# A change to a kernel

A Trainium2 kernel in Tile for eight cores. Each change is traced through the code before it is run; then its result is given, and at the end why.

## The inputs

From the reference program:

~~~python
D_MODEL = 2048
BATCH = 1
SEQ = 1024
DEPTH = 1
D_MIX = D_MODEL
D_HGRN = D_MIX // 2
D_GLA = D_MIX - D_HGRN
HGRN_DK = 128
HGRN_HEADS = D_HGRN // HGRN_DK
HGRN_DV = D_HGRN // HGRN_HEADS
GLA_HEADS = 4
GLA_DK_TOTAL = D_GLA // 2
GLA_DK = GLA_DK_TOTAL // GLA_HEADS
GLA_DV = D_GLA // GLA_HEADS
GLA_GATE_RANK = 16
GLA_GATE_TAU = 16.0
PLE_DIM = 256
CHUNK = 64
EPS = 1e-6
IN_SPLITS = [D_HGRN, D_HGRN, D_HGRN, D_HGRN,
             GLA_DK_TOTAL, GLA_DK_TOTAL, D_GLA, D_GLA,
             GLA_GATE_RANK]
D_IN = sum(IN_SPLITS)
kernel_name = "hgrn2_gla_parallel_heads_ple"
_drawn_inputs = setup_float32
def setup_float32(seed: int = 0) -> dict:
    key = jax.random.key(0)
    ks = jax.random.split(key, 16)
    f32 = jnp.float32
    nrm = lambda k, shape, s: (jax.random.normal(k, shape, f32) * s)
    gain = lambda k, shape: 1.0 + 0.02 * jax.random.normal(k, shape, f32)
    return {
        "x": jax.random.normal(ks[0], (BATCH, SEQ, D_MODEL), f32),
        "p": jax.random.normal(ks[1], (DEPTH, BATCH, SEQ, PLE_DIM), f32),
        "norm_mix_w": gain(ks[2], (DEPTH, D_MODEL)),
        "w_in": nrm(ks[3], (DEPTH, D_MODEL, D_IN), D_MODEL ** -0.5),
        "hgrn_lb": nrm(ks[4], (DEPTH + 1, D_HGRN), 0.1),
        "gla_gate_w2": nrm(ks[5], (DEPTH, GLA_GATE_RANK, GLA_DK_TOTAL), GLA_GATE_RANK ** -0.5),
        "gla_gate_b": nrm(ks[6], (DEPTH, GLA_DK_TOTAL), 0.01),
        "hgrn_norm_w": gain(ks[7], (DEPTH, D_HGRN)),
        "gla_norm_w": gain(ks[8], (DEPTH, D_GLA)),
        "w_out": nrm(ks[9], (DEPTH, D_MIX, D_MODEL), D_MIX ** -0.5),
        "ple_proj": nrm(ks[10], (DEPTH, PLE_DIM, D_MODEL), PLE_DIM ** -0.5),
        "ple_norm_w": gain(ks[11], (DEPTH, D_MODEL)),
        "ple_gate_norm_w": gain(ks[12], (DEPTH, D_MODEL)),
        "ple_gate_w": nrm(ks[13], (DEPTH, D_MODEL, D_MODEL), D_MODEL ** -0.5),
        "ple_gate_b": nrm(ks[14], (DEPTH, D_MODEL), 0.01),
        "final_norm_w": gain(ks[15], (D_MODEL,)),
    }
def setup_float32(seed=0):
    import zlib
    import numpy as np
    out = dict(_drawn_inputs(seed))
    spreads = {}
    factors = {'norm_mix_w': 3.28,
     'hgrn_lb': 8.0,
     'gla_gate_b': 30.002,
     'hgrn_norm_w': 86.989,
     'gla_norm_w': 91.462,
     'ple_norm_w': 200.0,
     'ple_gate_norm_w': 64.0,
     'ple_gate_b': 200.0,
     'final_norm_w': 20.712}
    for name, (base, spread) in spreads.items():
        noise = np.random.default_rng([zlib.crc32(name.encode()), seed]).standard_normal(out[name].shape)
        drawn = base * np.exp(spread * noise) if base else spread * noise
        out[name] = __import__('jax').numpy.asarray(drawn.astype(out[name].dtype))
    for name, factor in factors.items():
        out[name] = (out[name] * factor).astype(out[name].dtype)
    return out
def setup_inputs():
    return {k: jnp.asarray(v).astype(jnp.bfloat16) for k, v in setup_float32(0).items()}
~~~

## The kernel

This version passes the check below.

~~~python
from contextlib import ExitStack
import numpy as np
from concourse import bass, mybir
from concourse.libnrt import PhysicalAddress, get_dma_mask_from_physical, logical_to_physical_core_id
from concourse.kernels.custom_comms.operand import DstId, remote_transfer
BF = mybir.dt.bfloat16
F32 = mybir.dt.float32
U16 = mybir.dt.uint16
ACT = mybir.ActivationFunctionType
OP = mybir.AluOpType
AX = mybir.AxisListType
POOL = mybir.EngineType.Pool
SP = mybir.EngineType.SP
DVE = mybir.EngineType.DVE
PEE = mybir.EngineType.PE
RG = [list(range(8))]
D = 2048
KT = 16
EPS = 1e-6
SCALE = 128.0 ** -0.5
LEVELS = (2, 4, 8, 16, 32, 64)
T = 512
def input_shard_spec():
    return {}
def core_of(arm, r):
    pd = logical_to_physical_core_id(arm.logical - arm.logical % 8 + r, arm.node_id_4, trn_type="TRN2")
    return PhysicalAddress.from_phys(pd), get_dma_mask_from_physical(int(arm) % 128, pd)
def level_masks():
    j = np.arange(128)[:, None]
    i = np.arange(128)[None, :]
    ms = [((j // 2 == i // 2) & (j <= i))]
    for m in (2, 4, 8):
        ms.append((j // (2 * m) == i // (2 * m)) & (j % (2 * m) < m) & (i % (2 * m) >= m))
    return np.stack([m.astype(np.float32) for m in ms], 1)
def halves(t, m):
    v = t.rearrange("p (n two m) -> p n two m", two=2, m=m)
    return v[:, :, 0, :], v[:, :, 1, :]
def kernel(tc, ins, outs):
    nc = tc.nc
    V, S, G, PE = nc.vector, nc.scalar, nc.gpsimd, nc.tensor
    x, out, w_in = ins["x"][0], outs[0][0], ins["w_in"][0]
    pid = nc.partition_id()
    half = pid // 4
    hg = pid % 4
    with (
        tc.sbuf_pool(name="big", bufs=1) as big,
        tc.sbuf_pool(name="one", bufs=1) as one,
        tc.sbuf_pool(name="two", bufs=2) as two,
        tc.psum_pool(name="pacc", bufs=3) as pacc,
        tc.psum_pool(name="ptp", bufs=2) as ptp,
        tc.psum_pool(name="psc", bufs=3) as psc,
        ExitStack() as order,
    ):
        def acc(shape=(128, 512), dt=F32):
            return pacc.tile(list(shape), dt, name="acc", tag="acc")
        def tps(shape, dt=BF):
            return ptp.tile(list(shape), dt, name="tp", tag="tp")
        def scb(shape=(128, 4, 128), dt=F32):
            return psc.tile(list(shape), dt, name="sc", tag="sc")
        WH, WG, GAT = 0, 32768, 32768 + 25088
        wf, wq, wi, wz = [big.tile([128, KT, 256], BF, name=f"wh{i}", offset=WH + 8192 * i) for i in range(4)]
        gv = big.tile([128, KT, 272], BF, name="gv", offset=WG)
        gkw = big.tile([128, KT, 128], BF, name="gkw", offset=WG + 8704)
        gqw = big.tile([128, KT, 128], BF, name="gqw", offset=WG + 12800)
        gz = big.tile([128, KT, 256], BF, name="gz", offset=WG + 16896)
        xt = [big.tile([128, D], BF, name=f"xt{i}", offset=GAT + 4096 * i) for i in range(4)]
        xs = [big.tile([128, D], BF, name=f"xs{i}", offset=GAT + 16384 + 4096 * i) for i in range(2)]
        idf = big.tile([128, 128], F32, name="idf", offset=GAT + 24576)
        mkf = big.tile([128, 512], F32, name="mkf", offset=GAT + 25088)
        po = big.tile([128, 4, 256], BF, name="po", offset=GAT + 27136)
        scr = big.tile([128, 1024], BF, name="scr", offset=GAT + 29184)
        UT = GAT + 32768
        uT = big.tile([128, KT, T], BF, name="uT", offset=UT)
        def wload(dst, col, n):
            nc.sync.dma_start(out=dst, in_=w_in[:, bass.ds(col, n)].rearrange("(k p) c -> p k c", p=128))
        def xload(i):
            nc.sync.dma_start(out=xt[i][:], in_=x[bass.ds(half * 512 + i * 128, 128), :])
        ident_d = nc.inline_tensor(np.eye(128, dtype=np.float32), name="ident_f32")
        masks_d = nc.inline_tensor(level_masks().reshape(128, 512), name="masks_f32")
        warm = one.tile([1, 8], F32, name="warm")
        V.memset(warm[:], 0.0)
        S.activation(out=warm[:], in_=warm[:], func=ACT.Silu)
        xload(0)
        nc.scalar.dma_start(out=idf[:], in_=ident_d[:, :])
        rows = one.tile([16, 2, 128], BF, name="rows")
        w2 = one.tile([16, 128], BF, name="w2")
        def row(i, n, ap):
            nc.sync.dma_start(out=rows[i:i + n, 1, :], in_=ap.rearrange("(a p) -> a p", p=128))
        nc.scalar.dma_start(out=rows[:, 0, :], in_=ins["norm_mix_w"][0].rearrange("(a p) -> a p", p=128))
        wload(gv[:, :, 0:256], hg * 256 + 5120, 256)
        nc.sync.dma_start(out=gv[:, :, 256:272], in_=w_in[:, 7168:7184].rearrange("(k p) c -> p k c", p=128))
        xload(1)
        xload(2)
        xload(3)
        wload(wf[:], hg * 256 + 1024, 256)
        for a in range(2):
            row(4 + 2 * a, 2, ins["hgrn_lb"][a, bass.ds(hg * 256, 256)])
        row(8, 2, ins["hgrn_norm_w"][0, bass.ds(hg * 256, 256)])
        row(10, 2, ins["gla_norm_w"][0, bass.ds(hg * 256, 256)])
        row(12, 1, ins["gla_gate_b"][0, bass.ds(hg * 128, 128)])
        row(0, 4, ins["ple_gate_norm_w"][0, bass.ds(hg * 512, 512)])
        nc.sync.dma_start(out=w2[:], in_=ins["gla_gate_w2"][0, :, bass.ds(hg * 128, 128)])
        wload(wq[:], hg * 256, 256)
        wload(gkw[:], hg * 128 + 4608, 128)
        wload(gqw[:], hg * 128 + 4096, 128)
        nc.sync.dma_start(out=mkf[:], in_=masks_d[:, :])
        wload(wi[:], hg * 256 + 2048, 256)
        wload(wz[:], hg * 256 + 3072, 256)
        wload(gz[:], hg * 256 + 6144, 256)
        nc.sync.dma_start(out=po[:], in_=ins["p"][0, 0, bass.ds(half * 512, 512), :].rearrange("(b p) c -> p b c", p=128))
        plw = one.tile([128, 2, 512], BF, name="plw")
        nc.sync.dma_start(out=plw[:], in_=ins["ple_proj"][0, :, bass.ds(hg * 512, 512)].rearrange("(k p) c -> p k c", p=128))
        pnw = one.tile([128, 512], BF, name="pnw")
        nc.sync.dma_start(out=pnw[:], in_=ins["ple_norm_w"][0:1, bass.ds(hg * 512, 512)].to_broadcast((128, 512)))
        mhalf = one.tile([128, 4], F32, name="mhalf")
        G.memset(mhalf[:], -0.5)
        def rsqrt_into(dst, src):
            G.tensor_tensor(out=dst, in0=src, in1=mhalf[:, 0:src.shape[1]], op=OP.pow)
        ident = one.tile([128, 128], BF, name="ident")
        V.tensor_copy(out=ident[:], in_=idf[:])
        prf = one.tile([128, 32], F32, name="prf")
        def params(i, n):
            prp = tps((128, 16))
            PE.transpose(prp[:, 0:n], rows[0:n, i, :], ident[0:n, 0:n])
            V.tensor_copy(out=prf[:, 16 * i:16 * i + n], in_=prp[:, 0:n])
        params(0, 16)
        nmw, pgw, gb1 = prf[:, 0:16], prf[:, 16:20], prf[:, 28:29]
        vH = one.tile([128, 4, 256], BF, name="vH")
        vG = one.tile([128, 4, 256], BF, name="vG")
        sz = one.tile([128, 4, 512], BF, name="sz")
        st = one.tile([128, 4, 4], F32, name="st")
        def token_proj(i, w, c, n):
            ps = acc((128, n))
            for k in range(KT):
                PE.matmul(ps[:], lhsT=uT[:, k, i * 128:(i + 1) * 128], rhs=w[:, k, c:c + n], start=(k == 0), stop=(k == KT - 1))
            return ps
        def make_u(i):
            s_ = st[:, i, :]
            S.activation(out=scr[:], in_=xt[i][:, 0:1024], func=ACT.Square, accum_out=s_[:, 0:1])
            if i == 0:
                V.scalar_tensor_tensor(out=xs[1][:, 0:1024], in0=xt[i][:, 1024:2048], scalar=1.0, in1=xt[i][:, 1024:2048], op0=OP.mult, op1=OP.mult, accum_out=s_[:, 1:2])
            else:
                S.activation(out=scr[:], in_=xt[i][:, 1024:2048], func=ACT.Square, accum_out=s_[:, 1:2])
            V.tensor_add(out=s_[:, 2:3], in0=s_[:, 0:1], in1=s_[:, 1:2])
            V.tensor_scalar(out=s_[:, 2:3], in0=s_[:, 2:3], scalar1=1.0 / D, scalar2=EPS, op0=OP.mult, op1=OP.add)
            rsqrt_into(s_[:, 3:4], s_[:, 2:3])
            V.tensor_scalar(out=xs[i % 2][:], in0=xt[i][:], scalar1=s_[:, 3:4], scalar2=None, op0=OP.mult)
            for q2 in range(2):
                tp = scb((128, 8, 128), BF)
                for a in range(8):
                    k = q2 * 8 + a
                    PE.transpose(tp[:, a, :], xs[i % 2][:, k * 128:(k + 1) * 128], ident[:])
                V.tensor_tensor(out=uT[:, q2 * 8:q2 * 8 + 8, i * 128:(i + 1) * 128], in0=tp[:], in1=nmw[:, q2 * 8:q2 * 8 + 8, None].to_broadcast((128, 8, 128)), op=OP.mult)
        with tc.manual_schedule(engines={DVE, POOL}):
            for i in range(4):
                make_u(i)
        glr = one.tile([128, 4, 16], BF, name="glr")
        for i in range(4):
            ps = token_proj(i, gv, 0, 272)
            S.copy(out=vG[:, i, :], in_=ps[:, 0:256])
            S.copy(out=glr[:, i, :], in_=ps[:, 256:272])
        params(1, 13)
        dl = one.tile([128, 2], F32, name="dl")
        V.tensor_sub(out=dl[:], in0=prf[:, 20:22], in1=prf[:, 22:24])
        lb = one.tile([128, 2], F32, name="lb")
        S.activation(out=lb[:], in_=dl[:], func=ACT.Tanh, scale=0.5)
        V.tensor_scalar(out=lb[:], in0=lb[:], scalar1=0.5, scalar2=0.5, op0=OP.mult, op1=OP.add)
        c0 = one.tile([128, 2], F32, name="c0")
        V.tensor_scalar(out=c0[:], in0=lb[:], scalar1=0.5, scalar2=0.5, op0=OP.mult, op1=OP.add)
        c1 = one.tile([128, 2], F32, name="c1")
        V.tensor_scalar(out=c1[:], in0=lb[:], scalar1=-0.5, scalar2=0.5, op0=OP.mult, op1=OP.add)
        c1n = one.tile([128, 2], F32, name="c1n")
        V.tensor_scalar(out=c1n[:], in0=lb[:], scalar1=0.5, scalar2=-0.5, op0=OP.mult, op1=OP.add)
        nws = one.tile([128, 4], F32, name="nws")
        V.tensor_scalar(out=nws[:, 0:2], in0=prf[:, 26:28], scalar1=SCALE, scalar2=None, op0=OP.mult)
        V.tensor_scalar(out=nws[:, 2:4], in0=prf[:, 24:26], scalar1=SCALE, scalar2=None, op0=OP.mult)
        mk = one.tile([128, 4, 128], U16, name="mk")
        G.tensor_copy(out=mk[:].rearrange("p a b -> p (a b)"), in_=mkf[:])
        Kz = [[one.tile([128, T], BF, name=f"kz{i}{j}") for j in range(2)] for i in range(2)]
        for a in Kz:
            for b in a:
                G.memset(b[:], 0.0)
        Ab = [one.tile([128, 4, 128], BF, name=f"Ab{i}") for i in range(3)]
        for a in Ab:
            G.memset(a[:], 0.0)
        Qi = [one.tile([128, T], BF, name=f"Qi{i}") for i in range(3)]
        Sl = big.tile([128, 4, 512], F32, name="Sl", offset=WH + 16384)
        Sb = one.tile([128, 3, 512], BF, name="Sb")
        Sf = [one.tile([128, 256], BF, name=f"Sf{i}") for i in range(2)]
        Sin = [one.tile([128, 256], BF, name=f"Sin{i}") for i in range(2)]
        for s_ in Sin:
            G.memset(s_[:], 0.0)
        Pc = one.tile([128, 3, 4], F32, name="Pc")
        OFF = (256, 384, 0)
        DV = (128, 128, 256)
        def t16(name, bufs=2):
            return two.tile([128, T], BF, name=name, tag=name, bufs=bufs)
        def t32(name, bufs=2):
            return two.tile([128, T], F32, name=name, tag=name, bufs=bufs)
        def feat_proj(w, c):
            ps = acc()
            for k in range(KT):
                PE.matmul(ps[:], lhsT=w[:, k, c:c + 128], rhs=uT[:, k, :], start=(k == 0), stop=(k == KT - 1))
            return ps
        def ladder(hd, q, k, F, E, kz):
            kev, kod = Kz[kz]
            R = t32("R", 3)
            r = {}
            f0, f1 = halves(F[:], 1)
            r0, r1 = halves(R[:], 1)
            q0, q1 = halves(q[:], 1)
            k0, k1 = halves(k[:], 1)
            Q1 = t16("Q1")
            a0, a1 = halves(Q1[:], 1)
            G.memset(r1, 1.0)
            G.tensor_copy(out=halves(kev[:], 1)[0], in_=k0)
            G.tensor_copy(out=halves(kod[:], 1)[1], in_=k1)
            S.copy(out=a0, in_=q0)
            S.copy(out=r0, in_=f1)
            E.tensor_tensor(op=OP.mult, out=a1, in0=q1, in1=f1)
            E.tensor_tensor(op=OP.mult, out=f1, in0=f1, in1=f0)
            for m in LEVELS:
                X = t16(f"X{m}")
                x0, x1 = halves(X[:], m)
                f0, f1 = halves(F[:], m)
                r0, r1 = halves(R[:], m)
                q0, q1 = halves(q[:], m)
                k0, k1 = halves(k[:], m)
                n = T // (2 * m)
                E.tensor_tensor(op=OP.mult, out=x0, in0=k0, in1=r0)
                E.tensor_tensor(op=OP.mult, out=x1, in0=q1, in1=f1)
                E.tensor_tensor(op=OP.mult, out=r0, in0=r0, in1=f1[:, :, m - 1:m].to_broadcast((128, n, m)))
                E.tensor_tensor(op=OP.mult, out=f1, in0=f1, in1=f0[:, :, m - 1:m].to_broadcast((128, n, m)))
                r[m] = X
            Ks = t16("Ks")
            E.tensor_tensor(op=OP.mult, out=Ks[:], in0=k[:], in1=R[:])
            E.tensor_tensor(op=OP.mult, out=Qi[hd][:], in0=q[:], in1=F[:])
            E.tensor_copy(out=Pc[:, hd, 0:3], in_=F[:].rearrange("p (c t) -> p c t", t=128)[:, 0:3, 127])
            r.update(kev=kev, kod=kod, Q1=Q1, q=q, Ks=Ks, F=F)
            return r
        def state_gen(hd, r):
            dv = DV[hd]
            v = (vH[:, :, 0:128], vH[:, :, 128:256], vG[:])[hd]
            o = OFF[hd]
            kp = tps((128, 4, 128))
            for c in range(4):
                PE.transpose(kp[:, c, :], r["Ks"][:, c * 128:(c + 1) * 128], ident[:])
            kT = two.tile([128, 4, 128], BF, name="kT", tag="kT")
            S.copy(out=kT[:], in_=kp[:])
            yield
            yield
            for c2 in range(0, 4, 512 // dv):
                sp = scb((128, 512 // dv, dv))
                for c in range(c2, c2 + 512 // dv):
                    PE.matmul(sp[:, c - c2, :], lhsT=kT[:, c, :], rhs=v[:, c, :], start=True, stop=True)
                for c in range(c2, c2 + 512 // dv):
                    if c == 0:
                        V.tensor_copy(out=Sl[:, 0, o:o + dv], in_=sp[:, 0, :])
                    else:
                        V.scalar_tensor_tensor(out=Sl[:, c, o:o + dv], in0=Sl[:, c - 1, o:o + dv], scalar=r["F"][:, c * 128 + 127:c * 128 + 128], in1=sp[:, c - c2, :], op0=OP.mult, op1=OP.add)
                yield
            S.copy(out=Sf[0][:, o - 256:o - 256 + dv] if hd < 2 else Sf[1][:], in_=Sl[:, 3, o:o + dv])
            for c in (1, 2):
                V.tensor_mul(out=Pc[:, hd, c:c + 1], in0=Pc[:, hd, c:c + 1], in1=Pc[:, hd, c - 1:c])
        def carry(hd):
            o, dv = OFF[hd], DV[hd]
            si = Sin[1][:] if hd == 2 else Sin[0][:, o - 256:o - 256 + dv]
            for c in range(3):
                V.scalar_tensor_tensor(out=Sb[:, c, o:o + dv], in0=si, scalar=Pc[:, hd, c:c + 1], in1=Sl[:, c, o:o + dv], op0=OP.mult, op1=OP.add)
        def score_gen(hd, r):
            A = Ab[hd]
            ch = [slice(c * 128, (c + 1) * 128) for c in range(4)]
            for i, m in enumerate((1, 2, 4, 8)):
                ps = scb()
                for c in range(4):
                    if m == 1:
                        PE.matmul(ps[:, c, :], lhsT=r["kev"][:, ch[c]], rhs=r["Q1"][:, ch[c]], start=True, stop=False)
                        PE.matmul(ps[:, c, :], lhsT=r["kod"][:, ch[c]], rhs=r["q"][:, ch[c]], start=False, stop=True)
                    else:
                        PE.matmul(ps[:, c, :], lhsT=r[m][:, ch[c]], rhs=r[m][:, ch[c]], start=True, stop=True)
                V.copy_predicated(out=A[:], mask=mk[:, i:i + 1, :].to_broadcast((128, 4, 128)), data=ps[:])
                yield
            for m in (16, 32, 64):
                ps = scb()
                for c in range(4):
                    PE.matmul(ps[:, c, :], lhsT=r[m][:, ch[c]], rhs=r[m][:, ch[c]], start=True, stop=True)
                for b in range(0, 128, 2 * m):
                    S.copy(out=A[b:b + m, :, b + m:b + 2 * m], in_=ps[b:b + m, :, b + m:b + 2 * m])
                yield
        def feat_gen(w, c, done):
            ps = acc()
            for k in range(KT):
                PE.matmul(ps[:], lhsT=w[:, k, c:c + 128], rhs=uT[:, k, :], start=(k == 0), stop=(k == KT - 1))
                yield
            done(ps)
        def token_gen(i, w, n, done):
            ps = acc((128, n))
            for k in range(KT):
                PE.matmul(ps[:], lhsT=uT[:, k, i * 128:(i + 1) * 128], rhs=w[:, k, 0:n], start=(k == 0), stop=(k == KT - 1))
                yield
            done(ps)
        def weave(main, side=(), every=4):
            side = iter(side)
            for n, _ in enumerate(main):
                if n % every == every - 1:
                    next(side, None)
            for _ in side:
                pass
        def part(main, side, every):
            for n, _ in enumerate(main):
                if n % every == every - 1:
                    next(side, None)
        order.enter_context(tc.manual_schedule(engines={PEE}))
        glrT = one.tile([16, T], BF, name="glrT")
        gF = t32("F", 3)
        def gate_gen():
            glrT_p = tps((16, T))
            for i in range(4):
                PE.transpose(glrT_p[:, i * 128:(i + 1) * 128], glr[:, i, :], ident[:])
            S.copy(out=glrT[:], in_=glrT_p[:])
            yield
            yield
            lg = acc()
            PE.matmul(lg[:], lhsT=w2[:], rhs=glrT[:], start=True, stop=True)
            ab, mx, mn = [big.tile([128, T], F32, name=f"gt{i}", offset=GAT + 2048 * i) for i in range(3)]
            gb1n = one.tile([128, 1], F32, name="gb1n")
            V.tensor_scalar(out=gb1n[:], in0=gb1, scalar1=-1.0, scalar2=None, op0=OP.mult)
            S.activation(out=ab[:], in_=lg[:], func=ACT.Abs, bias=gb1)
            S.activation(out=mx[:], in_=lg[:], func=ACT.Relu, scale=-1.0, bias=gb1n[:])
            S.activation(out=ab[:], in_=ab[:], func=ACT.Exp, scale=-1.0)
            S.activation(out=ab[:], in_=ab[:], func=ACT.Ln, bias=1.0)
            G.tensor_tensor(out=mn[:], in0=mx[:], in1=ab[:], op=OP.add)
            S.activation(out=gF[:], in_=mn[:], func=ACT.Exp, scale=-1.0 / 16.0)
            yield
        pT = one.tile([128, 2, 512], BF, name="pT")
        def pt_gen():
            pT_p = scb((128, 2, 512), BF)
            for a in range(2):
                for b in range(4):
                    PE.transpose(pT_p[:, a, b * 128:(b + 1) * 128], po[:, b, a * 128:(a + 1) * 128], ident[:])
                yield
            S.copy(out=pT[:], in_=pT_p[:])
        Fh = [t32("F", 3) for _ in range(2)]
        kk = [t16("k", 3) for _ in range(3)]
        qq = [t16("q", 3) for _ in range(3)]
        def put_f(hd):
            def done(ps):
                th = t32("R", 3)
                S.activation(out=th[:], in_=ps[:], func=ACT.Tanh, scale=0.5)
                S.activation(out=Fh[hd][:], in_=th[:], func=ACT.Identity, scale=c1[:, hd:hd + 1], bias=c0[:, hd:hd + 1])
                S.activation(out=kk[hd][:], in_=th[:], func=ACT.Identity, scale=c1n[:, hd:hd + 1], bias=c1[:, hd:hd + 1])
            return done
        def put(dst, func=ACT.Copy):
            return lambda ps: S.activation(out=dst, in_=ps[:], func=func)
        weave(feat_gen(wf, 0, put_f(0)), gate_gen(), 4)
        weave(feat_gen(wq, 0, put(qq[0][:], ACT.Silu)))
        lad = {0: ladder(0, qq[0], kk[0], Fh[0], V, 0)}
        weave(feat_gen(gkw, 0, put(kk[2][:])))
        weave(feat_gen(gqw, 0, put(qq[2][:])))
        lad[2] = ladder(2, qq[2], kk[2], gF, G, 1)
        weave(feat_gen(wf, 128, put_f(1)), pt_gen(), 8)
        sg = score_gen(0, lad[0])
        part(feat_gen(wq, 128, put(qq[1][:], ACT.Silu)), sg, 4)
        for i in range(4):
            part(token_gen(i, wi, 256, put(vH[:, i, :])), sg, 4)
        lad[1] = ladder(1, qq[1], kk[1], Fh[1], V, 0)
        Yb = [one.tile([128, 4, 512], BF, name=f"Yb{b}") for b in range(4)]
        Hb = [one.tile([128, 4, 516], U16, name=f"Hb{b}") for b in range(4)]
        Fs = [one.tile([128, 4, 2], U16, name=f"Fs{b}") for b in range(4)]
        gat = [big.tile([128, 8, 512], BF, name=f"gat{b}", offset=GAT + 8192 * b) for b in range(4)]
        with tc.collective(replica_groups=RG, shared_outs=[t[:] for t in (*Sin, *Yb, *Hb, *Fs, *gat)], sems=18) as cc:
            def send_state(i):
                for arm in tc.SwitchCoreId([POOL], n=512):
                    me = arm.logical % 8
                    if me < 4:
                        pa, m = core_of(arm, me + 4)
                        cc.remote_dma(Sin[i][:], Sf[i][:], remote_sem=cc.sems[i], pid=pa.pnc, routing_id=pa.rid, dma_engine_mask=m)
                    else:
                        cc.wait_entry_barrier(synchronizes=[])
                        cc.wait_inc(cc.sems[i], 8, acquire=[Sin[i][:]])
            def share(sem, src, dst):
                for arm in tc.SwitchCoreId([POOL], n=512):
                    me = arm.logical % 8
                    tr = []
                    for d in range(4):
                        pa, m = core_of(arm, me - me % 4 + d)
                        assert m == 0xFFFF
                        tr.append(remote_transfer(dst_ids=[DstId(rid=pa.rid, pnc=pa.pnc)], dma_engine_mask=0xF << (4 * d),
                                                  remote_sem=cc.sems[sem].sem, src=src[:], dst=dst[:, me % 4, :]))
                    cc.remote_dma_fused(tr)
                cc.wait_inc(cc.sems[sem], 16, acquire=[dst[:]])
            wo = big.tile([128, KT, 512], BF, name="wo", offset=WH)
            nc.sync.dma_start(out=wo[:], in_=ins["w_out"][0, :, bass.ds(hg * 512, 512)].rearrange("(k p) c -> p k c", p=128))
            wg_at, wz_at, ut_at = [WG], [WG + 16896], [UT]
            def late(at, shape, dt, name):
                n = int(np.prod(shape[1:])) * (4 if dt == F32 else 2)
                t = big.tile(list(shape), dt, name=name, offset=at[0])
                at[0] += (n + 31) // 32 * 32
                return t
            rot = {}
            def spin(name, dt=BF, n=512, at=None, bufs=2):
                if name not in rot:
                    rot[name] = [0, [late(at or wg_at, (128, n), dt, f"{name}{i}") for i in range(bufs)]]
                r_ = rot[name]
                r_[0] += 1
                return r_[1][r_[0] % len(r_[1])]
            xq = late(wg_at, (128, 4, 512), BF, "xq")
            nc.sync.dma_start(out=xq[:], in_=x[bass.ds(half * 512, 512), bass.ds(hg * 512, 512)].rearrange("(b p) c -> p b c", p=128))
            er = late(wg_at, (128, 4, 512), BF, "er")
            def z_gen(i, w, o):
                return token_gen(i, w, 256, put(sz[:, i, o:o + 256], ACT.Silu))
            weave(z_gen(0, wz, 256), state_gen(0, lad[0]), 4)
            weave(z_gen(0, gz, 0))
            weave(z_gen(1, wz, 256), state_gen(1, lad[1]), 5)
            send_state(0)
            weave(z_gen(1, gz, 0), state_gen(2, lad[2]), 4)
            send_state(1)
            sg = score_gen(1, lad[1])
            part(z_gen(2, wz, 256), sg, 3)
            for _ in sg:
                pass
            for hd in range(2):
                carry(hd)
            weave(score_gen(2, lad[2]))
            carry(2)
            def readout(b):
                o = scb((128, 512))
                bs = slice(b * 128, (b + 1) * 128)
                for n, hd in enumerate((2, 0, 1)):
                    os_ = slice(OFF[hd], OFF[hd] + DV[hd])
                    v = (vH[:, b, 0:128], vH[:, b, 128:256], vG[:, b, :])[hd]
                    if b == 0:
                        s_prev = Sin[1][:] if hd == 2 else Sin[0][:, OFF[hd] - 256:OFF[hd] - 256 + DV[hd]]
                    else:
                        s_prev = Sb[:, b - 1, os_]
                    PE.matmul(o[:, os_], lhsT=Ab[hd][:, b, :], rhs=v, start=(n == 0), stop=False, skip_group_check=True)
                    PE.matmul(o[:, os_], lhsT=Qi[hd][:, bs], rhs=s_prev, start=False, stop=True, skip_group_check=True)
                ss = two.tile([128, 4], F32, name="ss", tag="ss")
                sq = spin("sq")
                for hd in range(3):
                    os_ = slice(OFF[hd], OFF[hd] + DV[hd])
                    S.activation(out=sq[:, os_], in_=o[:, os_], func=ACT.Square, scale=SCALE / DV[hd] ** 0.5, accum_out=ss[:, hd:hd + 1])
                V.tensor_scalar(out=ss[:, 0:3], in0=ss[:, 0:3], scalar1=EPS, scalar2=None, op0=OP.add)
                rs = two.tile([128, 4], F32, name="rs", tag="rs")
                rsqrt_into(rs[:, 0:3], ss[:, 0:3])
                y = spin("y", bufs=4)
                for hd in range(3):
                    os_ = slice(OFF[hd], OFF[hd] + DV[hd])
                    V.scalar_tensor_tensor(out=y[:, os_], in0=o[:, os_], scalar=rs[:, hd:hd + 1], in1=sz[:, b, os_], op0=OP.mult, op1=OP.mult)
                return y
            def send_y(b, y):
                tp = tps((128, 4, 128))
                for j in range(4):
                    PE.transpose(tp[:, j, :], y[:, j * 128:(j + 1) * 128], ident[:])
                ym = spin("ym")
                V.tensor_tensor(out=ym[:].rearrange("p (j t) -> p j t", j=4), in0=tp[:], in1=nws[:, :, None].to_broadcast((128, 4, 128)), op=OP.mult)
                share(2 + b, ym, Yb[b])
            ys = [readout(0)]
            weave(z_gen(2, gz, 0))
            ys.append(readout(1))
            weave(z_gen(3, wz, 256))
            ys.append(readout(2))
            weave(z_gen(3, gz, 0))
            gw = big.tile([128, KT, 512], BF, name="gw", offset=WH + 16384)
            nc.sync.dma_start(out=gw[:], in_=ins["ple_gate_w"][0, :, bass.ds(hg * 512, 512)].rearrange("(k p) c -> p k c", p=128))
            gbb = late(ut_at, (128, 512), BF, "gbb")
            nc.sync.dma_start(out=gbb[:], in_=ins["ple_gate_b"][0:1, bass.ds(hg * 512, 512)].to_broadcast((128, 512)))
            fnw = late(ut_at, (128, 512), BF, "fnw")
            nc.sync.dma_start(out=fnw[:], in_=ins["final_norm_w"][bass.ds(hg * 512, 512)].rearrange("(a d) -> a d", a=1).to_broadcast((128, 512)))
            Hm = [late(ut_at, (128, 516), U16, f"Hm{b}") for b in range(4)]
            def e_batch(b):
                ps = acc()
                for a in range(2):
                    PE.matmul(ps[:], lhsT=pT[:, a, b * 128:(b + 1) * 128], rhs=plw[:, a, :], start=(a == 0), stop=(a == 1))
                sq = spin("sq")
                S.activation(out=sq[:], in_=ps[:], func=ACT.Square, accum_out=Hm[b][:, 514:516].bitcast(F32))
                V.tensor_mul(out=er[:, b, :], in0=ps[:], in1=pnw[:])
            send_y(0, ys[0])
            e_batch(0)
            ys.append(readout(3))
            e_batch(1)
            send_y(1, ys[1])
            e_batch(2)
            send_y(2, ys[2])
            e_batch(3)
            send_y(3, ys[3])
            hf = [late(ut_at, (128, 512), F32, f"hf{b}") for b in range(4)]
            def w_out(b):
                ps = acc()
                for s in range(4):
                    for j in range(4):
                        k = 8 + 2 * s + j if j < 2 else 2 * s + j - 2
                        PE.matmul(ps[:], lhsT=Yb[b][:, s, j * 128:(j + 1) * 128], rhs=wo[:, k, :], start=(s + j == 0), stop=(s + j == 6))
                V.tensor_add(out=hf[b][:], in0=ps[:], in1=xq[:, b, :])
            def share_h(b):
                hb = spin("hb", at=ut_at, bufs=1)
                V.tensor_copy(out=hb[:], in_=hf[b][:])
                sq = spin("sq")
                S.activation(out=sq[:], in_=hf[b][:], func=ACT.Square, accum_out=Hm[b][:, 512:514].bitcast(F32))
                tp = tps((128, 4, 128))
                for j in range(4):
                    PE.transpose(tp[:, j, :], hb[:, j * 128:(j + 1) * 128], ident[:])
                V.tensor_tensor(out=Hm[b][:, 0:512].bitcast(BF).rearrange("p (j t) -> p j t", j=4), in0=tp[:], in1=pgw[:, :, None].to_broadcast((128, 4, 128)), op=OP.mult)
                share(6 + b, Hm[b], Hb[b])
            def gate(b):
                sm = two.tile([128, 4], F32, name="sm", tag="sm")
                sums = Hb[b][:].rearrange("p s f -> p (s f)").bitcast(F32).rearrange("p (s f) -> p f s", s=4)[:, 256:258, :]
                V.reduce_sum(out=sm[:, 0:2], in_=sums, axis=AX.X)
                V.tensor_scalar(out=sm[:, 0:2], in0=sm[:, 0:2], scalar1=1.0 / D, scalar2=EPS, op0=OP.mult, op1=OP.add)
                rsqrt_into(sm[:, 2:4], sm[:, 0:2])
                e2 = spin("e2", at=wz_at)
                V.tensor_scalar(out=e2[:], in0=er[:, b, :], scalar1=sm[:, 3:4], scalar2=0.5, op0=OP.mult, op1=OP.mult)
                ps = acc()
                for s in range(4):
                    for j in range(4):
                        PE.matmul(ps[:], lhsT=Hb[b][:, s, j * 128:(j + 1) * 128].bitcast(BF), rhs=gw[:, 4 * s + j, :], start=(s + j == 0), stop=(s + j == 6))
                return sm, e2, ps
            def gate_out(b, sm, e2, ps):
                lgt = spin("lgt", F32, at=wz_at)
                V.scalar_tensor_tensor(out=lgt[:], in0=ps[:], scalar=sm[:, 2:3], in1=gbb[:], op0=OP.mult, op1=OP.add)
                S.activation(out=lgt[:], in_=lgt[:], func=ACT.Tanh, scale=0.5)
                V.scalar_tensor_tensor(out=lgt[:], in0=lgt[:], scalar=1.0, in1=e2[:], op0=OP.add, op1=OP.mult)
                V.tensor_add(out=hf[b][:], in0=hf[b][:], in1=lgt[:])
                fm = two.tile([128, 2], U16, name="fm", tag="fm")
                sq = spin("sq")
                S.activation(out=sq[:], in_=hf[b][:], func=ACT.Square, accum_out=fm[:].bitcast(F32))
                share(10 + b, fm, Fs[b])
            def finish(b):
                fs = two.tile([128, 2], F32, name="fs", tag="fs")
                V.reduce_sum(out=fs[:, 0:1], in_=Fs[b][:].rearrange("p s f -> p (s f)").bitcast(F32), axis=AX.X)
                V.tensor_scalar(out=fs[:, 0:1], in0=fs[:, 0:1], scalar1=1.0 / D, scalar2=EPS, op0=OP.mult, op1=OP.add)
                rsqrt_into(fs[:, 1:2], fs[:, 0:1])
                om = spin("om", at=wz_at)
                V.scalar_tensor_tensor(out=om[:], in0=hf[b][:], scalar=fs[:, 1:2], in1=fnw[:], op0=OP.mult, op1=OP.mult)
                for arm in tc.SwitchCoreId([POOL, SP], n=512):
                    me = arm.logical % 8
                    pa, m = core_of(arm, 0)
                    cc.remote_dma(gat[b][:, me, :], om[:], remote_sem=cc.sems[14 + b], pid=pa.pnc, routing_id=pa.rid, dma_engine_mask=m)
                    if me == 0:
                        cc.wait_inc(cc.sems[14 + b], 4 * 16 + 4 * 8, acquire=[gat[b][:]])
                        for q in range(2):
                            nc.sync.dma_start(out=out[512 * q + 128 * b:512 * q + 128 * b + 128, :].rearrange("p (r f) -> p r f", f=512), in_=gat[b][:, 4 * q:4 * q + 4, :])
            w_out(0)
            w_out(1)
            share_h(0)
            w_out(2)
            share_h(1)
            w_out(3)
            share_h(2)
            g = gate(0)
            share_h(3)
            for b in range(4):
                gate_out(b, *g)
                if b < 3:
                    g = gate(b + 1)
                finish(b)
~~~

## The check

Each version is built for the chip and then run in the instruction-level simulator with its race detector on. The run must end, and the outputs must be finite and agree with the reference within bounds. A version can fail by a data race, a semaphore race, a deadlock, NaN or inf, wrong values, a read of memory that it has not written, or a refusal by the build. The simulator fills memory that was never written with NaN and refuses most reads of bytes that still belong to an earlier tile. Tile gives a tile its slot at its first write; tiles of one tag take their slots in the order in which the code first writes them, while other ready work may be reordered; a deadlock over slots is found when the kernel is built. The race detector takes semaphore waits and drains, with what follows from them, as order. Queue order serves between TensorE's matmuls and transposes, except in the row-tile case below; on another engine it does not order a compute instruction's write after an earlier compute instruction's read, whatever the distance. It also counts as data races, when nothing orders them, two engines on one PSUM bank and 32-partition quadrant, reads included; two matmuls from different row tiles of one tiling mode into one bank and quadrant; and two Pool instructions in which different Q7 cores both read or both write the same 16 partitions, the cores being counted from each operand's start partition. A wait on an engine's compute instruction covers its earlier compute instructions. Most reads of SBUF or PSUM bytes last written under another tensor's name are refused, padding included.

## Change 1, to the kernel above

~~~diff
--- before.py
+++ after.py
@@ -69,7 +69,7 @@
         mkf = big.tile([128, 512], F32, name="mkf", offset=GAT + 25088)
         po = big.tile([128, 4, 256], BF, name="po", offset=GAT + 27136)
         scr = big.tile([128, 1024], BF, name="scr", offset=GAT + 29184)
-        UT = GAT + 32768
+        UT = GAT + 33024
         uT = big.tile([128, KT, T], BF, name="uT", offset=UT)
         def wload(dst, col, n):
             nc.sync.dma_start(out=dst, in_=w_in[:, bass.ds(col, n)].rearrange("(k p) c -> p k c", p=128))
@@ -112,6 +112,7 @@
         nc.sync.dma_start(out=plw[:], in_=ins["ple_proj"][0, :, bass.ds(hg * 512, 512)].rearrange("(k p) c -> p k c", p=128))
         pnw = one.tile([128, 512], BF, name="pnw")
         nc.sync.dma_start(out=pnw[:], in_=ins["ple_norm_w"][0:1, bass.ds(hg * 512, 512)].to_broadcast((128, 512)))
+        G.tensor_scalar(out=pnw[:], in0=pnw[:], scalar1=0.5, scalar2=None, op0=OP.mult)
         mhalf = one.tile([128, 4], F32, name="mhalf")
         G.memset(mhalf[:], -0.5)
         def rsqrt_into(dst, src):
@@ -184,7 +185,7 @@
         for a in Ab:
             G.memset(a[:], 0.0)
         Qi = [one.tile([128, T], BF, name=f"Qi{i}") for i in range(3)]
-        Sl = big.tile([128, 4, 512], F32, name="Sl", offset=WH + 16384)
+        Sl = big.tile([128, 4, 512], F32, name="Sl", offset=WG)
         Sb = one.tile([128, 3, 512], BF, name="Sb")
         Sf = [one.tile([128, 256], BF, name=f"Sf{i}") for i in range(2)]
         Sin = [one.tile([128, 256], BF, name=f"Sin{i}") for i in range(2)]
@@ -212,9 +213,14 @@
             k0, k1 = halves(k[:], 1)
             Q1 = t16("Q1")
             a0, a1 = halves(Q1[:], 1)
-            G.memset(r1, 1.0)
-            G.tensor_copy(out=halves(kev[:], 1)[0], in_=k0)
-            G.tensor_copy(out=halves(kod[:], 1)[1], in_=k1)
+            if hd == 1:
+                V.memset(r1, 1.0)
+                S.copy(out=halves(kev[:], 1)[0], in_=k0)
+                S.copy(out=halves(kod[:], 1)[1], in_=k1)
+            else:
+                G.memset(r1, 1.0)
+                G.tensor_copy(out=halves(kev[:], 1)[0], in_=k0)
+                G.tensor_copy(out=halves(kod[:], 1)[1], in_=k1)
             S.copy(out=a0, in_=q0)
             S.copy(out=r0, in_=f1)
             E.tensor_tensor(op=OP.mult, out=a1, in0=q1, in1=f1)
@@ -322,7 +328,7 @@
             yield
             lg = acc()
             PE.matmul(lg[:], lhsT=w2[:], rhs=glrT[:], start=True, stop=True)
-            ab, mx, mn = [big.tile([128, T], F32, name=f"gt{i}", offset=GAT + 2048 * i) for i in range(3)]
+            ab, mx, mn = [big.tile([128, T], F32, name=f"gt{i}", offset=GAT + 16384 + 2048 * i) for i in range(3)]
             gb1n = one.tile([128, 1], F32, name="gb1n")
             V.tensor_scalar(out=gb1n[:], in0=gb1, scalar1=-1.0, scalar2=None, op0=OP.mult)
             S.activation(out=ab[:], in_=lg[:], func=ACT.Abs, bias=gb1)
@@ -366,9 +372,8 @@
         lad[1] = ladder(1, qq[1], kk[1], Fh[1], V, 0)
         Yb = [one.tile([128, 4, 512], BF, name=f"Yb{b}") for b in range(4)]
         Hb = [one.tile([128, 4, 516], U16, name=f"Hb{b}") for b in range(4)]
-        Fs = [one.tile([128, 4, 2], U16, name=f"Fs{b}") for b in range(4)]
-        gat = [big.tile([128, 8, 512], BF, name=f"gat{b}", offset=GAT + 8192 * b) for b in range(4)]
-        with tc.collective(replica_groups=RG, shared_outs=[t[:] for t in (*Sin, *Yb, *Hb, *Fs, *gat)], sems=18) as cc:
+        gat = [big.tile([128, 8, 516], U16, name=f"gat{b}", offset=GAT + 8256 * b) for b in range(4)]
+        with tc.collective(replica_groups=RG, shared_outs=[t[:] for t in (*Sin, *Yb, *Hb, *gat)], sems=14) as cc:
             def send_state(i):
                 for arm in tc.SwitchCoreId([POOL], n=512):
                     me = arm.logical % 8
@@ -391,7 +396,7 @@
                 cc.wait_inc(cc.sems[sem], 16, acquire=[dst[:]])
             wo = big.tile([128, KT, 512], BF, name="wo", offset=WH)
             nc.sync.dma_start(out=wo[:], in_=ins["w_out"][0, :, bass.ds(hg * 512, 512)].rearrange("(k p) c -> p k c", p=128))
-            wg_at, wz_at, ut_at = [WG], [WG + 16896], [UT]
+            sl_at, wg_at, wz_at, ut_at = [WG], [WG + 8192], [WG + 16896], [UT]
             def late(at, shape, dt, name):
                 n = int(np.prod(shape[1:])) * (4 if dt == F32 else 2)
                 t = big.tile(list(shape), dt, name=name, offset=at[0])
@@ -406,23 +411,29 @@
                 return r_[1][r_[0] % len(r_[1])]
             xq = late(wg_at, (128, 4, 512), BF, "xq")
             nc.sync.dma_start(out=xq[:], in_=x[bass.ds(half * 512, 512), bass.ds(hg * 512, 512)].rearrange("(b p) c -> p b c", p=128))
-            er = late(wg_at, (128, 4, 512), BF, "er")
             def z_gen(i, w, o):
                 return token_gen(i, w, 256, put(sz[:, i, o:o + 256], ACT.Silu))
             weave(z_gen(0, wz, 256), state_gen(0, lad[0]), 4)
-            weave(z_gen(0, gz, 0))
-            weave(z_gen(1, wz, 256), state_gen(1, lad[1]), 5)
+            weave(z_gen(1, wz, 256))
+            weave(z_gen(2, wz, 256), state_gen(2, lad[2]), 4)
+            send_state(1)
+            weave(z_gen(3, wz, 256))
+            gw = big.tile([128, KT, 512], BF, name="gw", offset=WH + 16384)
+            nc.sync.dma_start(out=gw[:], in_=ins["ple_gate_w"][0, :, bass.ds(hg * 512, 512)].rearrange("(k p) c -> p k c", p=128))
+            weave(z_gen(0, gz, 0), state_gen(1, lad[1]), 4)
             send_state(0)
-            weave(z_gen(1, gz, 0), state_gen(2, lad[2]), 4)
-            send_state(1)
             sg = score_gen(1, lad[1])
-            part(z_gen(2, wz, 256), sg, 3)
-            for _ in sg:
+            part(z_gen(1, gz, 0), sg, 3)
+            sg2 = score_gen(2, lad[2])
+            zg = z_gen(2, gz, 0)
+            for g_ in (sg, sg2):
+                for _ in g_:
+                    for _ in range(3):
+                        next(zg, None)
+            for _ in zg:
                 pass
-            for hd in range(2):
+            for hd in (2, 0, 1):
                 carry(hd)
-            weave(score_gen(2, lad[2]))
-            carry(2)
             def readout(b):
                 o = scb((128, 512))
                 bs = slice(b * 128, (b + 1) * 128)
@@ -443,7 +454,7 @@
                 V.tensor_scalar(out=ss[:, 0:3], in0=ss[:, 0:3], scalar1=EPS, scalar2=None, op0=OP.add)
                 rs = two.tile([128, 4], F32, name="rs", tag="rs")
                 rsqrt_into(rs[:, 0:3], ss[:, 0:3])
-                y = spin("y", bufs=4)
+                y = spin("y", bufs=4, at=sl_at)
                 for hd in range(3):
                     os_ = slice(OFF[hd], OFF[hd] + DV[hd])
                     V.scalar_tensor_tensor(out=y[:, os_], in0=o[:, os_], scalar=rs[:, hd:hd + 1], in1=sz[:, b, os_], op0=OP.mult, op1=OP.mult)
@@ -454,15 +465,13 @@
                     PE.transpose(tp[:, j, :], y[:, j * 128:(j + 1) * 128], ident[:])
                 ym = spin("ym")
                 V.tensor_tensor(out=ym[:].rearrange("p (j t) -> p j t", j=4), in0=tp[:], in1=nws[:, :, None].to_broadcast((128, 4, 128)), op=OP.mult)
-                share(2 + b, ym, Yb[b])
-            ys = [readout(0)]
-            weave(z_gen(2, gz, 0))
-            ys.append(readout(1))
-            weave(z_gen(3, wz, 256))
-            ys.append(readout(2))
+                yms[b] = ym
+            def share_y(b):
+                share(2 + b, yms[b], Yb[b])
+            yms = {}
+            er = late(sl_at, (128, 4, 512), BF, "er")
+            ys = [readout(0), readout(1)]
             weave(z_gen(3, gz, 0))
-            gw = big.tile([128, KT, 512], BF, name="gw", offset=WH + 16384)
-            nc.sync.dma_start(out=gw[:], in_=ins["ple_gate_w"][0, :, bass.ds(hg * 512, 512)].rearrange("(k p) c -> p k c", p=128))
             gbb = late(ut_at, (128, 512), BF, "gbb")
             nc.sync.dma_start(out=gbb[:], in_=ins["ple_gate_b"][0:1, bass.ds(hg * 512, 512)].to_broadcast((128, 512)))
             fnw = late(ut_at, (128, 512), BF, "fnw")
@@ -474,16 +483,21 @@
                     PE.matmul(ps[:], lhsT=pT[:, a, b * 128:(b + 1) * 128], rhs=plw[:, a, :], start=(a == 0), stop=(a == 1))
                 sq = spin("sq")
                 S.activation(out=sq[:], in_=ps[:], func=ACT.Square, accum_out=Hm[b][:, 514:516].bitcast(F32))
-                V.tensor_mul(out=er[:, b, :], in0=ps[:], in1=pnw[:])
+                S.copy(out=er[:, b, :], in_=ps[:])
+            ys.append(readout(2))
             send_y(0, ys[0])
             e_batch(0)
             ys.append(readout(3))
+            share_y(0)
+            send_y(1, ys[1])
+            share_y(1)
             e_batch(1)
-            send_y(1, ys[1])
             e_batch(2)
             send_y(2, ys[2])
+            share_y(2)
             e_batch(3)
             send_y(3, ys[3])
+            share_y(3)
             hf = [late(ut_at, (128, 512), F32, f"hf{b}") for b in range(4)]
             def w_out(b):
                 ps = acc()
@@ -509,7 +523,7 @@
                 V.tensor_scalar(out=sm[:, 0:2], in0=sm[:, 0:2], scalar1=1.0 / D, scalar2=EPS, op0=OP.mult, op1=OP.add)
                 rsqrt_into(sm[:, 2:4], sm[:, 0:2])
                 e2 = spin("e2", at=wz_at)
-                V.tensor_scalar(out=e2[:], in0=er[:, b, :], scalar1=sm[:, 3:4], scalar2=0.5, op0=OP.mult, op1=OP.mult)
+                V.scalar_tensor_tensor(out=e2[:], in0=er[:, b, :], scalar=sm[:, 3:4], in1=pnw[:], op0=OP.mult, op1=OP.mult)
                 ps = acc()
                 for s in range(4):
                     for j in range(4):
@@ -521,25 +535,26 @@
                 S.activation(out=lgt[:], in_=lgt[:], func=ACT.Tanh, scale=0.5)
                 V.scalar_tensor_tensor(out=lgt[:], in0=lgt[:], scalar=1.0, in1=e2[:], op0=OP.add, op1=OP.mult)
                 V.tensor_add(out=hf[b][:], in0=hf[b][:], in1=lgt[:])
-                fm = two.tile([128, 2], U16, name="fm", tag="fm")
                 sq = spin("sq")
-                S.activation(out=sq[:], in_=hf[b][:], func=ACT.Square, accum_out=fm[:].bitcast(F32))
-                share(10 + b, fm, Fs[b])
-            def finish(b):
-                fs = two.tile([128, 2], F32, name="fs", tag="fs")
-                V.reduce_sum(out=fs[:, 0:1], in_=Fs[b][:].rearrange("p s f -> p (s f)").bitcast(F32), axis=AX.X)
-                V.tensor_scalar(out=fs[:, 0:1], in0=fs[:, 0:1], scalar1=1.0 / D, scalar2=EPS, op0=OP.mult, op1=OP.add)
-                rsqrt_into(fs[:, 1:2], fs[:, 0:1])
-                om = spin("om", at=wz_at)
-                V.scalar_tensor_tensor(out=om[:], in0=hf[b][:], scalar=fs[:, 1:2], in1=fnw[:], op0=OP.mult, op1=OP.mult)
-                for arm in tc.SwitchCoreId([POOL, SP], n=512):
+                om = spin("om", U16, 516, at=wz_at)
+                S.activation(out=sq[:], in_=hf[b][:], func=ACT.Square, accum_out=om[:, 512:514].bitcast(F32))
+                V.tensor_mul(out=om[:, 0:512].bitcast(BF), in0=hf[b][:], in1=fnw[:])
+                for arm in tc.SwitchCoreId([POOL], n=512):
                     me = arm.logical % 8
                     pa, m = core_of(arm, 0)
-                    cc.remote_dma(gat[b][:, me, :], om[:], remote_sem=cc.sems[14 + b], pid=pa.pnc, routing_id=pa.rid, dma_engine_mask=m)
-                    if me == 0:
-                        cc.wait_inc(cc.sems[14 + b], 4 * 16 + 4 * 8, acquire=[gat[b][:]])
+                    cc.remote_dma(gat[b][:, me, 0:514], om[:, 0:514], remote_sem=cc.sems[10 + b], pid=pa.pnc, routing_id=pa.rid, dma_engine_mask=m)
+            def finish(b):
+                for arm in tc.SwitchCoreId([POOL, SP, DVE], n=512):
+                    if arm.logical % 8 == 0:
+                        cc.wait_inc(cc.sems[10 + b], 4 * 16 + 4 * 8, acquire=[gat[b][:]])
+                        fs = two.tile([128, 4], F32, name="fs", tag="fs")
+                        V.reduce_sum(out=fs[:, 0:2], in_=gat[b][:].rearrange("p r f -> p (r f)").bitcast(F32).rearrange("p (q s f) -> p q f s", q=2, s=4)[:, :, 256, :], axis=AX.X)
+                        V.tensor_scalar(out=fs[:, 0:2], in0=fs[:, 0:2], scalar1=1.0 / D, scalar2=EPS, op0=OP.mult, op1=OP.add)
+                        rsqrt_into(fs[:, 2:4], fs[:, 0:2])
                         for q in range(2):
-                            nc.sync.dma_start(out=out[512 * q + 128 * b:512 * q + 128 * b + 128, :].rearrange("p (r f) -> p r f", f=512), in_=gat[b][:, 4 * q:4 * q + 4, :])
+                            g4 = gat[b][:, 4 * q:4 * q + 4, 0:512].bitcast(BF)
+                            V.tensor_scalar(out=g4, in0=g4, scalar1=fs[:, 2 + q:3 + q], scalar2=None, op0=OP.mult)
+                            nc.sync.dma_start(out=out[512 * q + 128 * b:512 * q + 128 * b + 128, :].rearrange("p (r f) -> p r f", f=512), in_=g4)
             w_out(0)
             w_out(1)
             share_h(0)
@@ -553,4 +568,6 @@
                 gate_out(b, *g)
                 if b < 3:
                     g = gate(b + 1)
-                finish(b)
+                if b > 0:
+                    finish(b - 1)
+            finish(3)
~~~

### Trace

1. Hunks in order.
 - `UT` moves from GAT+32768 to GAT+33024.
 - `pnw` is halved in place on Pool.
 - `Sl` moves from WH+16384 to WG.
 - The ladder of `hd == 1` uses V and S for its memset and two copies.
 - The `gt` tiles move to GAT+16384.
 - `Fs` goes; `gat` becomes four U16 [128, 8, 516] tiles, 8256 bytes apart; `sems` goes from 18 to 14.
 - `sl_at` is new; `wg_at` starts at WG+8192; `er` and `y` move to `sl_at`.
 - The z projections, state generators, sends, scores and carries are reordered; the `gw` load is earlier.
 - `share_y` is split from `send_y`; `er` becomes a plain copy and `e2` multiplies by `pnw`.
 - `om` becomes U16 [128, 516] with a sum in its tail. The final normalisation runs on core 0, one batch later.

2. Base addresses. WG = 32768. GAT = 32768 + 25088 = 57856, that is WG+25088. Four `gat` tiles of 8*516*2 = 8256 bytes take 33024, so they end exactly at the new `UT`. The old tiles under them are `xt`, `xs`, `idf`, `mkf`, `po`, `scr` and `gt`, and their last reads precede the collective. At `ut_at`: `gbb` 1024, `fnw` 1024, `Hm` 4*1056 = 4224, `hf` 8192, `hb` 1024, in all 15488, inside the 16384 of `uT`. The last `uT` read is `z_gen(3, gz, 0)`, before the first write there by `gbb`. The bases close.

3. `pnw`: does Pool touch PSUM or unwritten bytes? `G.tensor_scalar(out=pnw[:], in0=pnw[:]...` is SBUF to SBUF and follows the load that writes the tile. The product er * rs * (pnw/2) equals the old er * pnw * rs * 0.5, apart from rounding. `S.copy(out=er[:, b, :], in_=ps[:])` reads PSUM from ScalarE, which is legal. Closed.

4. `Sl` at WG covers WG..WG+8192, the bytes of `gv` (8704). `gv` is last read in the `token_proj` loop, before any state generator. `Sl` is read by `carry` and by the `Sf` copies. In `sl_at`, `er` takes WG..WG+4096 and four `y` tiles take WG+4096..WG+8192, since `er = late(sl_at...` stands before `readout(0)`. The first writes to `er` and `y` come after `for hd in (2, 0, 1): carry(hd)`, so `Sl` can be released first. Closed.

5. `wg_at` from WG+8192: `xq` 4096 to WG+12288, `sq` 2*1024 to WG+14336, `ym` 2*1024 to WG+16384. `gz` begins at WG+16896. `gv`, `gkw` and `gqw` are finished before the collective. Closed.

6. `gw` covers `wi` and `wz`. All four `z_gen(.., wz, 256)` calls stand before its load, and `wi` was last read for `vH`. Closed.

7. State order 0, 2, 1. `Ks` has two slots for ladders 0, 2, 1; the third needs `Ks` of head 0, released by the transposes of `state_gen(0)`, which are still first in the TensorE order. `Sf[0]` carries heads 0 and 1, and `send_state(0)` follows `state_gen(1)`; `Sf[1]` carries head 2 and `send_state(1)` follows `state_gen(2)`. The level tiles of head 0 are released by `score_gen(0)`, which has seven yields and gets 4 steps plus 4 per token batch before ladder 1. `part(z_gen(1, gz, 0), sg, 3)` advances seven-yield `sg` five times; the loop over `(sg, sg2)` finishes both, and `zg` is drained after. Closed.

8. Ladder 1 on V and S: `r1`, `kev` and `kod` are SBUF tiles, written on the same strided halves as before. The `kz` pair 0 is re-used after `score_gen(0)`. Closed.

9. Semaphores: 0 and 1 state, 2 to 5 `Yb`, 6 to 9 `Hb`, 10 to 13 `gat`. That makes 14. The wait value 4*16 + 4*8 is unchanged, with one remote DMA per core per batch. No index is doubled.

10. Final sums: `gat` as F32 is [128, 8*258]; in the view `p (q s f)` f is 258 and index 256 is U16 columns 512:514, which is where `om[:, 512:514].bitcast(F32)` lands. Each half reduces over its four cores. The scaling by `fs` commutes with `fnw`. The values close.

11. Space at `wz_at`, starting at WG+16896: does the wider `om` still fit under GAT? `e2` is 2*1024 = 2048, to WG+18944. `lgt` is F32, 2*2048 = 4096, to WG+23040. `om` is 516*2 = 1032, padded by `at[0] += (n + 31) // 32 * 32` to 1056. So `om0` starts at WG+23040 and `om1` at WG+24096. `om1` ends at WG+24096+1032 = WG+25128. GAT is WG+25088. The last 40 bytes of `om1` lie on the first 40 bytes of `gat0`, columns 0 to 19 of `gat[0][:, 0, :]`. With the old width, 2048 + 4096 + 2048 = 8192 met GAT exactly; the new total is 8256. The overlap stands.

12. Which batch uses `om1`? `spin` raises `r_[0]` first, so batch 0 takes `r_[1][1]`, that is `om1`; batch 1 takes `om0`, batch 2 `om1`, batch 3 `om0`. In batch 0, `S.activation(... accum_out=om[:, 512:514].bitcast(F32))` is the first write of `om1`, and its product with `fnw` follows. The DMA then reads `om1` and names `gat[0][:, me, 0:514]` as destination.

13. Can Tile order the two lifetimes? Case one: `gat0` holds its bytes first, as a shared output of the collective. Then the first write of `om1` waits for the release of `gat0`. The last accesses of `gat0` are in `finish(0)`: the wait for semaphore 10, `V.reduce_sum`, the in-place scaling and the output DMA. That wait needs the DMAs out of `om1`. So `om1` waits on `gat0` and `gat0` on `om1`. Case two: `om1` holds its bytes first. Then `gat0` waits for the release of `om1`, which comes no earlier than the DMA of batch 0 reading `om1`, and not before batch 2. That DMA is also the one into `gat0`, so `gat0` waits on itself. Either case is a cycle over slots.

14. Could the overlap be harmless, being 40 bytes? Were the tiles not tracked as sharing bytes, core 0 would receive `gat[0][:, 0, 0:20]` over the tail of its own `om1`, which holds the sum and, in columns 496:512, products; batch 2 would rewrite those bytes too. That would be a race or wrong values. Tile gives slots by bytes at an explicit offset, as the many re-used offsets here rely on, so the cycle is met first, at build.

15. Forecast. The other hunks close: legal operands, matched counts, ordered writers. The 64 extra bytes at `wz_at`, 40 of them in the `om1` tile itself, push `om1` into `gat0` while both are live, and neither can be released before the other. This is certain on every schedule and precedes any simulated access. A deadlock over slots, found when the kernel is built, is expected.

Verdict before the run: it deadlocks (chance of passing: 4 in 100).

### Result

The version deadlocked.

~~~text
concourse.bass_interp.DeadlockException: Deadlock detected!
Tile om1_7071 (needed by I-7072, InstActivation from kernel.py::540) is waiting for a slot of tag 'offset=56864 bytes=1056 bufs=1 align_bytes=32' of pool 'big' (bufs=1); live tiles on the bytes of that tag's free slots: gat0_828.
If tiles on the same bytes must be live at the same time, give one of them other bytes, for example with offset= or a larger ring window.
Core 0, ins I-7074, BassTileSwitchBlock from kernel.py::542 deadlocked waiting for instruction I-7072, InstActivation from kernel.py::540 to complete in instruction I-7074
Core 0, ins I-7074, BassTileSwitchBlock from kernel.py::542 deadlocked waiting for instruction I-7073, InstTensorTensor from kernel.py::541 to complete in instruction I-7074
Core 0, ins I-7615, BassTileSwitchBlock from kernel.py::542 deadlocked waiting for instruction I-7517, InstRemoteDMAHostgenTriggerAnt from kernel.py::545 to start in instruction I-7615
Core 0, ins I-7615, BassTileSwitchBlock from kernel.py::542 deadlocked waiting for instruction I-7215, InstRemoteDMAHostgenTriggerAnt from kernel.py::545 to start in instruction I-7615
Core 0, ins I-7615, BassTileSwitchBlock from kernel.py::542 deadlocked waiting for instruction I-7442, InstRemoteDMAHostgenTriggerAnt from kernels/tile_own_cc6dd20e17b
~~~

## Trying a fix

Step 11 found it: offset 56864 is WG+24096, where `om1` starts; its 1056-byte slot passes GAT = 57856 = WG+25088 into `gat0_828`, the live tile. I-7072 is the `accum_out` activation, its first write. `wz_at` needs 8256 bytes; WG+16384 to WG+16896 is spare once `gqw` is dead.

~~~diff
--- before.py
+++ after.py
@@ -397,5 +397,5 @@
             wo = big.tile([128, KT, 512], BF, name="wo", offset=WH)
             nc.sync.dma_start(out=wo[:], in_=ins["w_out"][0, :, bass.ds(hg * 512, 512)].rearrange("(k p) c -> p k c", p=128))
-            sl_at, wg_at, wz_at, ut_at = [WG], [WG + 8192], [WG + 16896], [UT]
+            sl_at, wg_at, wz_at, ut_at = [WG], [WG + 8192], [WG + 16384], [UT]
             def late(at, shape, dt, name):
                 n = int(np.prod(shape[1:])) * (4 if dt == F32 else 2)
~~~

`xq`, `sq` and `ym` end at WG+16384. From there `e2` runs to WG+18432, `lgt` to WG+22528 and `om` to WG+24640, 448 bytes below GAT. `gqw` and `gz`, the earlier tiles there, are last read before `gate(0)`. The deadlock may have hidden a fault in the new `finish`, where `fs` is first written inside a switch arm and `gat` is scaled in place; that is the main risk. Chance of passing: 77 in 100.

The patched version passed the check.

The run confirms that `om1` needed bytes clear of `gat0`, and that `finish` with `fs` inside the arm holds for the check; the patched version was not run on a chip. The patch cures the fault and keeps the whole change. It starts the region 512 bytes earlier, of which the wider `om` needs 64 and 448 stay free below GAT. `e20`, the tile at the start of the region, now also waits for `gqw`, finished long before. Any 32-byte step from WG+16384 up to WG+16832 keeps the region clear of both `ym` and `gat0`.

## Why change 1 failed

Tiles whose bytes overlap cannot be live together, as the message states: the later one waits until the earlier one is released. Here the release of `gat0` needs the reads in `finish(0)`. Those reads come behind `cc.wait_inc` with its `acquire=` of `gat0`, and here that comes behind the batch-0 sends out of `om1`. So `om1` waits for `gat0`, and the release of `gat0` waits for the sends out of `om1`. Before the change `om` was 1024 bytes wide, and the tiles of `wz_at` ended exactly at GAT.

On a chip. The build stops while the instructions are being ordered, so no program exists and nothing reaches a chip.

The trace in hindsight. Steps 11 to 13 decided it and hold in what the verdict needs: the byte sum, batch 0 taking `om1`, and the cycle through `finish(0)`. The wait that step 13 lists among the accesses of `gat0` is only a declaration; the reads after it are what wait for the sends. The message settles the alternative of step 13 in favour of its case one, and step 14's question whether tiles at explicit offsets are tracked by bytes: they are. The patched version's pass supports the closings of steps 2 to 10, since it keeps those hunks, with one start of step 11 moved. Step 14's race on untracked tiles was not run.

To carry over. When a tile packed by a running offset is widened, re-add the padded sizes of every tile in that region up to the next fixed offset, and check whether the tile beyond is live at the same time.
